# A change to a kernel

A Trainium2 kernel in raw Bass. Each change is traced through the code before it is run; then its result is given, and at the end why.

## The inputs

From the reference program:

~~~python
D_MODEL = 1024
BATCH = 1
SEQ = 512
DEPTH = 1
GRID_W = 64
CTX_LEN = 256
D_MIX = D_MODEL
RET_HEADS = 4
RET_WIDTH = D_MIX // 2
RET_DK = RET_WIDTH // RET_HEADS
RET_DV = RET_WIDTH // RET_HEADS
GLA_HEADS = 4
GLA_WIDTH = D_MIX - RET_WIDTH
GLA_DV = GLA_WIDTH // GLA_HEADS
GLA_DK = GLA_DV // 2
GLA_RANK = 16
GLA_GATE_NORM = 16.0
CHUNK = 64
ROPE_BASE = 10000.0
N_KEYS = 128
N_EXPERTS = N_KEYS * N_KEYS
PEER_HEADS = 8
PEER_TOPK = 16
PEER_DQ = 256
PEER_BLOCK = 128
N_MOD = 6
EPS = 1e-6
IN_SIZES = (RET_WIDTH, RET_WIDTH, RET_WIDTH, RET_WIDTH,
            GLA_HEADS * GLA_DK, GLA_HEADS * GLA_DK, GLA_WIDTH, GLA_WIDTH,
            GLA_RANK, GLA_RANK)
IN_COLS = sum(IN_SIZES)
F32 = jnp.float32
PLE_DIM = 256
D_MIX_2 = D_MODEL
CONV_WIDTH = D_MIX_2 // 2
CONV_HEADS = 8
POOL_WIDTH = D_MIX_2 - CONV_WIDTH
POOL_WINDOWS = (2, 4, 8, 16)
POOL_GROUP = POOL_WIDTH // len(POOL_WINDOWS)
IN_PROJ_WIDTH = 3 * CONV_WIDTH + POOL_WIDTH
CONV_K = 3
PEER_QDIM = 256
def setup_inputs(seed=0):
    out = dict(first_inputs(seed))
    for name, value in second_inputs(seed + 1).items():
        if name != "x":
            out[name + "_2"] = value
    return out
def setup_inputs(seed=0):
    import zlib
    import numpy as np
    out = dict(_drawn_inputs(seed))
    spreads = {}
    factors = {'norm1_w': 2.829,
     'gla_gk_bias_f': 3.721,
     'gla_gk_bias_b': 3.542,
     'g_ple_2': 7.811,
     'norm2_w': 2.708}
    for name, (base, spread) in spreads.items():
        noise = np.random.default_rng([zlib.crc32(name.encode()), seed]).standard_normal(out[name].shape)
        drawn = base * np.exp(spread * noise) if base else spread * noise
        out[name] = __import__('jax').numpy.asarray(drawn.astype(out[name].dtype))
    for name, factor in factors.items():
        out[name] = (out[name] * factor).astype(out[name].dtype)
    return out
~~~

## The kernel

This version passes the check below. Parts that the changes do not touch are left out, as marked.

~~~python
import numpy as np
from contextlib import ExitStack
import concourse.bass as bass
from concourse import mybir
P = 128
F32 = mybir.dt.float32
U32 = mybir.dt.uint32
ALU = mybir.AluOpType
ACT = mybir.ActivationFunctionType
AX_X = mybir.AxisListType.X
D = 1024
KT = D // P
L = 512
TT = L // P
# ... lines 15 to 25 left out
CW = 512
RING = 3
FWD, BWD = 0, 1
PH = 8
TOPK = 16
NKEYS = 128
PQ = PH * 2 * P
# ... lines 33 to 62 left out
CHUNK_LAST_JOB.update({("w_mod", CW * i): ("mod", i) for i in range(4)})
CHUNK_LAST_JOB.update({("w_mod", CW * i): ("modT", i) for i in range(6, 10)})
SUMMED_CHUNKS = (6, 7, 8, 9, 4, 5, 10, 11)
for _n in range(2):
    CHUNK_LAST_JOB.update({("w_mod", CW * (4 + _n)): ("g1", _n), ("w_mod", CW * (10 + _n)): ("g2", _n),
# ... lines 68 to 95 left out
STATS = ([("n1", t) for t in range(TT)] + [("nf", t) for t in range(TT - 1)] + [("gm", t) for t in range(TT - 1)]
         + [("nf", TT - 1), ("gm", TT - 1)] + [("gf", t) for t in range(TT)] + [("gp", t) for t in range(TT)]
         + [("fin", t) for t in range(TT)])
DIAGS = [s for s in STATS if s[0] not in ("nf", "fin")]
# ... lines 100 to 102 left out
        self.bank, self.before, self.turn, self.last_in = [], [], 0, {}
    def add(self, name, who, bank=None):
        if bank is None:
            bank, self.turn = self.turn, (self.turn + 1) % 8
        self.bank.append(bank)
        self.before.append(self.last_in.get(bank))
        self.last_in[bank] = len(self.names)
        self.names.append(name)
        self.who.append(who)
        self.total[who] += 1
        self.rank.append(self.total[who])
# ... lines 114 to 117 left out
def plan_jobs():
    jobs = PsumJobs()
    def tile(name, t, banks=(None, None), engines="AD"):
        for half, (who, bank) in enumerate(zip(engines, banks)):
            jobs.add(("nt", name, t, half), who, bank)
# ... lines 123 to 193 left out
            jobs.add(("kT", keys, g), "A")
        if keys == 0:
            jobs.add(("g2", 1), "D")
        jobs.add((name, 1, 0), "D")
        tile(norm, 0)
        jobs.add((name, 1, 1), "D", 6)
        for t in (2, 3):
            for n in range(2):
                jobs.add((name, t, n), "D", 2 + n)
            tile(norm, t - 1, (6, 7), "AD" if t == 2 else "AA")
        tile(norm, 3, (2, 3), "AA")
    project_and_normalise("wo", 0, "n1")
    for t in range(TT):
        tile("gm", t, (6, 7) if t < TT - 1 else (0, 1))
    for j in range(4):
        jobs.add(("cc", j), "A", 4 + 2 * j if j < 2 else None)
        jobs.add(("cv", j), "D", 5 + 2 * j if j < 2 else None)
    for g in range(4):
        jobs.add(("pu", g), "A")
    for j in range(4):
        jobs.add(("cb", j), "D")
    for g in range(4):
        jobs.add(("py", g), "A")
# ... lines 217 to 230 stand in the diff
    with ExitStack() as ctx:
        def sb(name, shape, dt=F32):
            return ctx.enter_context(nc.sbuf_tensor(name, shape, dt))
        def sem(name):
            return ctx.enter_context(nc.semaphore(name))
        X = sb("X", [P, TT, D])
        hT = sb("hT", [P, KT, L])
        ring = sb("ring", [P, RING * KT * CW])
        const = sb("const", [P, N_CONST])
        row_a = sb("row_a", [P, D])
        row_b = sb("row_b", [P, D])
        cols = sb("cols", [P, N_VEC])
        silu = sb("silu", [P, KT, 2])
        mod = sb("mod", [P, 6 * KT, 2])
        gain = sb("gain", [P, 3, KT])
        stat = sb("stat", [P, 4, TT + TC])
        tstat = sb("tstat", [P, 4, TT])
        hstat = sb("hstat", [P, 4, 2 * TT * HEADS])
        lg = sb("lg", [P, 4, 8])
        chunk_dec = sb("chunk_dec", [P, 4, TT])
        SCR = 25600
        scr = sb("scr", [P, SCR])
        banks = ctx.enter_context(nc.psum_tensor("banks", [P, 8 * 512], F32))
# ... lines 254 to 302 left out
        mod_rows = at(row_b, 0, 2, CW)[0:2]
# ... lines 304 to 306 left out
        w_q = at(scr, 8192, KT, PQ)
# ... lines 308 to 320 left out
        neg_max = at(scr, o + 80, 1)
        exp_s = at(scr, o + 96, TOPK)
        exp_sum = at(scr, o + 112, 1)
        exp_inv = at(scr, o + 113, 1)
        gate = at(scr, o + 128, 2, TOPK)
        picked = at(scr, o + 160, 2, TOPK)
        idx_f = at(scr, o + 192, TOPK)
        dots = at(scr, o + 208, 2, TOPK)
        gelu = at(scr, o + 240, 2, TOPK)
        weight = at(scr, o + 272, 2, TOPK)
        tile_diag = at(scr, o + 384, 3, P)
        key_i = sb("key_i", [P, 2, TOPK], U32)
        pos_i = sb("pos_i", [P, TOPK], U32)
        pos_ab = sb("pos_ab", [P, 2, TOPK], U32)
        idx = sb("idx", [P, IDX_SLOTS, TOPK], U32)
        mix = at(scr, 4096, KT, L)
        w_in_2 = w_q
        z_pad = [at(scr, 514 * i, 514) for i in range(2)]
        u_pad = [at(scr, 1028 + 528 * i, 528) for i in range(2)]
        win = [at(scr, 2084 + 528 * i, 528) for i in range(2)]
        c_gate = at(const, C_COS, 2, L)
        inv_cnt = at(const, C_AHEAD, 4, L)
        pool_w = at(scr, 24576, 4, P)
# ... lines 344 to 350 stand in the diff
        emptied = {"A": sem("act_emptied"), "D": sem("dve_emptied")}
        ident_in, const_in, vec_in, x_in, ctx_in, lg_in = sem("ident_in"), sem("const_in"), sem("vec_in"), sem("x_in"), sem("ctx_in"), sem("lg_in")
        lr_in, row_a_in, row_b_in = sem("lr_in"), sem("row_a_in"), sem("row_b_in")
        gap_zeroed = sem("gap_zeroed")
        chunk_in = [sem(f"chunk_in{i}") for i in range(RING)]
        w_q_in, w_mix_in, w_proj_in, inv_in, pool_w_in, p_in, out_done = (sem("w_q_in"), sem("w_mix_in"), sem("w_proj_in"), sem("inv_in"), sem("pool_w_in"), sem("p_in"),
                                                     sem("out_done"))
        silu_done, mod_step, mod_sum, gains_done, keys_in = sem("silu_done"), sem("mod_step"), sem("mod_sum"), sem("gains_done"), sem("keys_in")
        sumsq, meansq, root, rstd, rows_scaled = sem("sumsq"), sem("meansq"), sem("root"), sem("rstd"), sem("rows_scaled")
        t_sq, t_mean, t_root, t_rstd, t_diag = sem("t_sq"), sem("t_mean"), sem("t_root"), sem("t_rstd"), sem("t_diag")
        x_new = sem("x_new")
        rotating, roped = sem("rotating"), sem("roped")
        lg_act, lg_step = sem("lg_act"), sem("lg_step")
        exps, mask_step = sem("exps"), sem("mask_step")
        ones_set = sem("ones_set")
        la_abs, la_exp, la_ln, la_done = sem("la_abs"), sem("la_exp"), sem("la_ln"), sem("la_done")
        rg_silu = sem("rg_silu")
        g_sub, g_exp, g_mul, kc_mul = sem("g_sub"), sem("g_exp"), sem("g_mul"), sem("kc_mul")
        state_half, p_masked = sem("state_half"), sem("p_masked")
        head_step, head_root, y_step, y_done = sem("head_step"), sem("head_root"), sem("y_step"), sem("y_done")
        wo_mul = sem("wo_mul")
        pads_zeroed, conv_step, pool_step, pooled = sem("pads_zeroed"), sem("conv_step"), sem("pool_step"), sem("pooled")
        ple_mul, out_ready = sem("ple_mul"), sem("out_ready")
# ... lines 374 to 378 left out
        q_done, q_copied, s_done, s_copied = sem("q_done"), sem("q_copied"), sem("s_done"), sem("s_copied")
# ... lines 380 to 387 left out
        def full(eng, *name):
            n = jobs.number(*name)
            eng.wait_ge(bank_ready, n + 1)
            return psum[jobs.bank[n]]
        def empty(eng, *name):
            n = jobs.number(*name)
            eng.wait_ge(emptied[jobs.who[n]], jobs.rank[n])
        def all_empty(eng, *last):
            for w, n in jobs.upto(jobs.number(*last) + 1).items():
                eng.wait_ge(emptied[w], n)
# ... lines 398 to 404 left out
        def _(sp):
            wide = {"w_mod": a["w_mod"][0], "w_in": a["w_in"][0], "w_out": a["w_out"][0],
                    "w_o_2": a["w_o_2"][0]}
            def load_chunk(n):
                name, c0 = CHUNKS[n]
                if n >= RING:
                    chunk_read(sp, n - RING)
                s = chunk_in[n % RING]
                if name in wide:
                    sp.dma_start(chunk(n), wide[name].rearrange("(k p) n -> p k n", p=P)[:, :, c0:c0 + CW]).then_inc(s, 16)
                else:
                    raw = at(ring, (n % RING) * KT * CW, 2 * PH, P)
                    sp.dma_start(raw, a["sub_keys_2"][0].rearrange("h s n d -> n (h s) d")).then_inc(s, 16)
            for name, rows in VEC:
# ... lines 419 to 421 left out
                sp.dma_start(vrows[VEC_AT[name]:VEC_AT[name] + rows, :],
                             flat.rearrange("(r p) -> r p", p=P)).then_inc(vec_in, 16)
            sp.dma_start(ident, consts[:, C_IDENT:C_IDENT + P]).then_inc(ident_in, 16)
            for n in range(RING):
                load_chunk(n)
            sp.dma_start(X[:, :, :], a["x"][0].rearrange("(t p) d -> p t d", p=P)).then_inc(x_in, 16)
            sp.dma_start(xc, a["ctx"][0].rearrange("(t p) d -> p t d", p=P)).then_inc(ctx_in, 16)
            sp.dma_start(lg[:, 0, 0:4], a["ret_decay_f"][0].partition_broadcast(P)).then_inc(lg_in, 16)
            sp.dma_start(lg[:, 0, 4:8], a["ret_decay_b"][0].partition_broadcast(P)).then_inc(lg_in, 16)
            load_chunk(3)
            sp.dma_start(const[:, P:], consts[:, P:]).then_inc(const_in, 16)
            load_chunk(4)
            sp.wait_ge(gap_zeroed, 2)
            for d in (FWD, BWD):
                sp.dma_start(w_lr[:, :, 32 * d:32 * d + RANK],
                             a["w_in"][0].rearrange("(k p) n -> p k n", p=P)[:, :, W_LR + RANK * d:W_LR + RANK * (d + 1)]
                             ).then_inc(lr_in, 16)
                up, bias = (a["gla_gk_up_f"], a["gla_gk_bias_f"]) if d == FWD else (a["gla_gk_up_b"], a["gla_gk_bias_b"])
                sp.dma_start(gk_up[32 * d:32 * d + RANK, 256 * d:256 * (d + 1)], up[0]).then_inc(lr_in, 16)
                sp.dma_start(gk_up[32 * d + RANK:32 * d + RANK + 1, 256 * d:256 * (d + 1)], bias).then_inc(lr_in, 16)
            for n in (5, 6, 8, 7):
                load_chunk(n)
            for n in range(9, chunk_number("w_in", W_RG) + 1):
                load_chunk(n)
            sp.wait_ge(head_step, 2 * TT)
            sp.dma_start(row_a[:, :], a["b_mod"][0, 2 * D:3 * D].partition_broadcast(P)).then_inc(row_a_in, 16)
            sp.dma_start(row_b[:, :], a["b_mod"][0, 5 * D:6 * D].partition_broadcast(P)).then_inc(row_b_in, 16)
            for n in range(chunk_number("w_mod", CW * 5), chunk_number("w_out") + 1):
                load_chunk(n)
            load_chunk(chunk_number("w_out", CW))
            load_chunk(chunk_number("w_mod", CW * 11))
            full(sp, "yT", KT - 1)
            sp.dma_start(raw_keys[:, :, 0, :], a["peer_k1"][0].rearrange("h n d -> n h d")).then_inc(keys_in, 16)
            sp.dma_start(raw_keys[:, :, 1, :], a["peer_k2"][0].rearrange("h n d -> n h d")).then_inc(keys_in, 16)
# ... lines 456 to 467 stand in the diff
                load_chunk(n)
# ... lines 469 to 477 stand in the diff
                sp.dma_start(out[0, t * P:(t + 1) * P, :], X[:, t, :]).then_inc(out_done, 16)
            sp.wait_ge(out_done, 16 * TT)
        @block.gpsimd
        def _(pool):
            nc.gpsimd.memset(w_lr[:, :, :], 0.0).then_inc(gap_zeroed, 1)
            nc.gpsimd.memset(gk_up, 0.0).then_inc(gap_zeroed, 1)
            def sum_chunks(which):
                for c in which:
                    n, i = chunk_number("w_mod", CW * c), SUMMED_CHUNKS.index(c)
                    pool.wait_ge(chunk_in[n % RING], 16 * (n // RING + 1))
                    w = chunk(n)
                    nc.gpsimd.tensor_tensor(w, w, silu[:, :, 0:1].to_broadcast([P, KT, CW]), ALU.mult).then_inc(mod_step, 1)
                    for step, half in enumerate((4, 2, 1)):
                        pool.wait_ge(mod_step, 3 * i + step + 1)
                        nc.gpsimd.tensor_tensor(w[:, 0:half, :], w[:, 0:half, :], w[:, half:2 * half, :], ALU.add
                                                ).then_inc(mod_step if half > 1 else mod_sum, 1)
            pool.wait_ge(silu_done, 1)
            sum_chunks(SUMMED_CHUNKS[:6])
            for h in range(HEADS):
                for d in (FWD, BWD):
                    empty(pool, "gs", h, d)
                    v = g_p[2 * h + d]
                    sign = 1 if d == FWD else -1
# ... lines 501 to 503 left out
            def gathers(layer, table_u, table_v, last_projection):
# ... lines 505 to 527 left out
                full(pool, *last_projection)
# ... lines 529 to 538 left out
        def _(pe):
# ... lines 540 to 553 left out
            def tile_rows(name, t):
                i = DIAGS.index((name, t))
                pe.wait_ge(t_diag, i + 1)
                for half in range(2):
                    o = begin("nt", name, t, half)
                    for k in range(4):
                        c0 = (4 * half + k) * P
                        last = mm(o[:, k * P:(k + 1) * P], X[:, t, c0:c0 + P], tile_diag[:, i % 3, :], 0, 1)
                    last.then_inc(bank_ready, 1)
# ... lines 563 to 773 left out
            def peer(layer, raw_keys, name, w, norm, beside):
                def scores(n, h, first=False):
                    q, s = psum[4 + h % 2][:, 0:2 * P], psum[4 + h % 2][:, 2 * P:4 * P]
                    if not first:
                        pe.wait_ge(s_copied, n - 1)
                    for half in range(2):
                        for k in range(KT):
                            c0 = (2 * h + half) * P
                            last = mm(q[:, half * P:(half + 1) * P], w_q[:, k, c0:c0 + P], x_cur[:, k, :], k, KT)
                    last.then_inc(q_done, 1)
# ... lines 784 to 822 left out
                tile_rows(norm, 0)
                all_empty(pe, "nt", norm, 0, 1)
                pe.wait_ge(w_q_in, 16 * (2 * layer + 1))
                pe.wait_ge(x_cur_set, layer * TT + 1)
                scores(layer * TT * PH, 0, first=True)
                block_rows()
                scores(layer * TT * PH + 1, 1, first=True)
                project(name, 1, w, (1,))
                for t in (2, 3):
                    project(name, t, w)
                    tile_rows(norm, t - 1)
                tile_rows(norm, 3)
                all_empty(pe, "nt", norm, 3, 1)
                with pe.Fori(0, TT - 1) as b:
                    token_block(b + layer * TT, True)
                token_block(TT - 1 + layer * TT, False, beside)
            w = [use_chunk("w_out", CW * n) for n in range(2)]
            empty(pe, "yT", KT - 2)
            empty(pe, "yT", KT - 1)
            def mix_products(o, c0, tokens):
                for k in range(KT):
                    last = mm(o[:, tokens], w_in_2[:, k, c0:c0 + P], hT[:, k, tokens], k, KT)
                return last
            def mix_cols(name, j, c0):
# ... lines 847 to 853 stand in the diff
                empty(pe, "nt", "gm", TT - 2, 0)
                empty(pe, "nt", "gm", TT - 2, 1)
                for name, j, c0 in which:
                    mix_products(psum[jobs.bank[jobs.number(name, j)]], c0, early)
            beside = {2 + t: (lambda t=t: tile_rows("gm", t)) for t in range(TT - 1)}
            beside[PH - 3] = lambda: early_products(begun[:2])
            beside[PH - 1] = lambda: early_products(begun[2:])
            peer(0, raw_keys.rearrange("p h s d -> p (h s) d"), "wo", w, "n1", beside)
            tile_rows("gm", TT - 1)
            all_empty(pe, "nt", "gm", TT - 1, 1)
            for name, j, c0 in begun:
# ... lines 865 to 877 stand in the diff
                pe.wait_ge(pooled, g + 1)
                mm(o[:, :], pool_w[:, g, :], mix[:, 4 + g, :], 0, 1).then_inc(bank_ready, 1)
            empty(pe, "cb", 3)
            empty(pe, "py", 3)
            w = [use_chunk("w_o_2", CW * n) for n in range(2)]
            def p_cols():
                pe.wait_ge(p_in, 16)
                for k in range(2):
                    o = begin("pT", k)
# ... lines 887 to 921 stand in the diff
                o = full(act, *name)
                n = int(np.prod(dst.shape[1:]))
                src = o[0:dst.shape[0], 0:n]
                if len(dst.shape) == 3:
                    src = src.rearrange("p (a b) -> p a b", b=dst.shape[2])
                return nc.scalar.activation(dst, src, ACT.Copy, scale=scale)
            def squares(tiles):
                for t, (rows, junk) in enumerate(tiles):
                    act.wait_ge(x_in if t < TT else ctx_in, 16)
                    nc.scalar.activation(junk, rows, ACT.Square, accum_out=stat[:, 0, t:t + 1]).then_inc(sumsq, 1)
                act.wait_ge(meansq, 1)
                nc.scalar.activation(stat[:, 2, :], stat[:, 1, :], ACT.Sqrt).then_inc(root, 1)
            def tile_square(name, t):
                nc.scalar.activation(hT[:, :, t * P:(t + 1) * P], X[:, t, :].rearrange("p (k d) -> p k d", d=P), ACT.Square,
                                     accum_out=tstat[:, 0, t:t + 1]).then_inc(t_sq, 1)
            def tile_root(name, t):
                act.wait_ge(t_mean, STATS.index((name, t)) + 1)
                nc.scalar.activation(tstat[:, 2, t:t + 1], tstat[:, 1, t:t + 1], ACT.Sqrt).then_inc(t_root, 1)
            def tile_out(name, t, gains, shifts):
                for half in range(2):
                    if jobs.who[jobs.number("nt", name, t, half)] == "A":
                        o = full(act, "nt", name, t, half)
                        for j in range(4):
                            k = 4 * half + j
                            ins = nc.scalar.activation(hT[:, k, t * P:(t + 1) * P], o[:, j * P:(j + 1) * P], ACT.Identity,
                                                       bias=shifts(k), scale=gains(k))
                        ins.then_inc(emptied["A"], 1)
            def added(name, t):
                empty(act, name, t, 1)
# ... lines 951 to 978 left out
            for k in range(0, KT, 2):
                o = full(act, "norm", 0, k)
                nc.scalar.activation(hT[:, k, :], o[:, :], ACT.Identity, bias=mod[:, k, 0:1], scale=gain[:, 0, k:k + 1]
                                     ).then_inc(emptied["A"], 1)
            for k in range(0, KT, 2):
                o = full(act, "normc", k)
# ... lines 985 to 1001 left out
            for name, c0, n in (("lr", 0, L), ("lrc", L, LC)):
                o = full(act, name)
# ... lines 1004 to 1007 left out
            for t in range(TT + TC):
                o = full(act, "la", t)
# ... lines 1010 to 1023 left out
            for p in range(PAIRS):
                for d in (FWD, BWD):
                    i, last = 2 * p + d, P - 1 if d == FWD else 0
                    o = full(act, "cumc", p, d)
# ... lines 1028 to 1050 left out
            for t in range(TT):
                if t >= 2:
                    act.wait_ge(y_done, 1 + t - 1)
                o = full(act, "gg", t)
# ... lines 1055 to 1057 left out
            def peer(layer, gelu_func, name, norm, gains, shifts, beside):
                def rows_of(it, b):
                    nc.scalar.activation(x_cur, hT[:, :, bass.ds(b * P, P)], ACT.Copy).then_inc(x_cur_set, 1)
                def scores_out(n, h):
                    act.wait_ge(q_done, n + 1)
# ... lines 1063 to 1066 left out
                    nc.scalar.activation(score[:, h % 2, :, :].rearrange("p a b -> p (a b)"), psum[4 + h % 2][:, 2 * P:4 * P],
                                         ACT.Copy).then_inc(s_copied, 1)
# ... lines 1069 to 1086 left out
                def token_block(it, b, more, beside={}):
                    for h in range(1, PH):
                        if h == PH - 1 and more:
                            hold(act, q_done, it * PH + PH)
# ... lines 1091 to 1094 left out
                added(name, 0)
                tile_square(norm, 0)
                tile_root(norm, 0)
                for g in range(4):
                    copy_out(kT[:, 4 * g:4 * g + 4, :], "kT", layer, g).then_inc(emptied["A"], 1)
                tile_out(norm, 0, gains, shifts)
                empty(act, "nt", norm, 0, 0)
                empty(act, "nt", norm, 0, 1)
# ... lines 1103 to 1107 left out
                for t in (1, 2):
                    added(name, t)
                    tile_square(norm, t)
                    tile_root(norm, t)
                tile_out(norm, 1, gains, shifts)
                softmax_exp(n0 + 1)
                tile_out(norm, 2, gains, shifts)
                added(name, 3)
                tile_square(norm, 3)
                tile_root(norm, 3)
                tile_out(norm, 3, gains, shifts)
                all_empty(act, "nt", norm, 3, 1)
# ... lines 1120 to 1123 left out
            no_shift = lambda k: 0.0
            mix_gain = lambda k: col("g_mix_2", k)
            early = range(TT - 1)
            def first_squares():
                act.wait_ge(x_added, TT)
                act.wait_ge(x_cur_set, TT)
                for t in early:
                    tile_square("nf", t)
                for t in early:
                    tile_root("nf", t)
            def second_squares():
                act.wait_ge(x_new, TT - 1)
                for t in early:
                    tile_square("gm", t)
                for t in early:
                    tile_root("gm", t)
            beside = {1: first_squares, 2: second_squares}
            for t in early:
                beside[4 + t] = lambda t=t: tile_out("gm", t, mix_gain, no_shift)
            peer(0, ACT.Gelu, "wo", "n1", lambda k: gain[:, 2, k:k + 1], lambda k: mod[:, 3 * KT + k, 0:1], beside)
            act.wait_ge(x_added, 1 + TT)
            tile_square("nf", TT - 1)
            tile_root("nf", TT - 1)
            act.wait_ge(x_new, TT)
            tile_square("gm", TT - 1)
            tile_root("gm", TT - 1)
            tile_out("gm", TT - 1, mix_gain, no_shift)
            for j in range(4):
                if j >= 2:
                    empty(act, "cv", j - 2)
                copy_out(c_gate[:, j % 2, :], "cc", j).then_inc(emptied["A"], 1)
            act.wait_ge(pads_zeroed, 4)
            for g in range(4):
                if g >= 2:
                    act.wait_ge(pooled, g - 1)
                copy_out(u_pad[g % 2][:, PAD:PAD + L], "pu", g).then_inc(emptied["A"], 1)
            for g in range(4):
                copy_out(yT[:, 4 + g, :], "py", g, scale=col("pool_scale_2", g)).then_inc(emptied["A"], 1)
            def ple_squares():
                act.wait_ge(x_added, 2 * TT)
# ... lines 1164 to 1199 stand in the diff
            dve.sem_inc(u_used, SLOTS)
            dve.sem_inc(routed, 2)
            dve.sem_inc(x_added, 1)
            def scale_rows(tiles):
                dve.wait_ge(sumsq, len(tiles))
                V.tensor_scalar(stat[:, 1, :], stat[:, 0, :], 1.0 / D, EPS, ALU.mult, ALU.add).then_inc(meansq, 1)
                dve.wait_ge(root, 1)
                V.reciprocal(stat[:, 3, :], stat[:, 2, :]).then_inc(rstd, 1)
                dve.wait_ge(rstd, 1)
                for t, (src, dst) in enumerate(tiles):
                    V.tensor_scalar(dst, src, stat[:, 3, t:t + 1], None, ALU.mult).then_inc(rows_scaled, 1)
            def tile_mean(name, t):
                dve.wait_ge(t_sq, STATS.index((name, t)) + 1)
                V.tensor_scalar(tstat[:, 1, t:t + 1], tstat[:, 0, t:t + 1], 1.0 / D, EPS, ALU.mult, ALU.add).then_inc(t_mean, 1)
            def tile_rstd(name, t):
                s = STATS.index((name, t))
                dve.wait_ge(t_root, s + 1)
                V.reciprocal(tstat[:, 3, t:t + 1], tstat[:, 2, t:t + 1]).then_inc(t_rstd, 1)
                dve.wait_ge(t_rstd, s + 1)
                if (name, t) in DIAGS:
                    i = DIAGS.index((name, t))
                    if i >= 3:
                        full(dve, "nt", *DIAGS[i - 3], 1)
                    V.tensor_scalar(tile_diag[:, i % 3, :], ident, tstat[:, 3, t:t + 1], None, ALU.mult).then_inc(t_diag, 1)
            def tile_stats(name, t):
                tile_mean(name, t)
                tile_rstd(name, t)
            def tile_out(name, t, gains, shifts):
                o = full(dve, "nt", name, t, 1)
                for k in range(4):
                    dst, src = hT[:, 4 + k, t * P:(t + 1) * P], o[:, k * P:(k + 1) * P]
                    if shifts is None:
                        ins = V.tensor_scalar(dst, src, gains(4 + k), None, ALU.mult)
                    else:
                        ins = V.tensor_scalar(dst, src, gains(4 + k), shifts(4 + k), ALU.mult, ALU.add)
                ins.then_inc(emptied["D"], 1)
            def tile_final(name, t, weights, done):
                tile_rstd(name, t)
                V.scalar_tensor_tensor(X[:, t, :], X[:, t, :], tstat[:, 3, t:t + 1], weights, ALU.mult, ALU.mult
                                       ).then_inc(done, 1)
            def modulation(c):
                o = full(dve, "mod", c)
                if c >= 2:
                    full(dve, "modT", c - 2)
                V.tensor_copy(mod_rows[:, c % 2, :], o[0:2, :]).then_inc(emptied["D"], 1)
            def modulation_cols(c):
                o = full(dve, "modT", c)
# ... lines 1247 to 1249 left out
            def summed_cols(c):
                o = full(dve, "modT", c)
# ... lines 1252 to 1255 left out
            o = full(dve, "cols")
            V.tensor_copy(cols[:, :], o[:, 0:N_VEC]).then_inc(emptied["D"], 1)
# ... lines 1258 to 1279 left out
            for k in range(1, KT, 2):
                o = full(dve, "norm", 0, k)
                V.tensor_scalar(hT[:, k, :], o[:, :], gain[:, 0, k:k + 1], mod[:, k, 0:1], ALU.mult, ALU.add
                                ).then_inc(emptied["D"], 1)
            for k in range(1, KT, 2):
                o = full(dve, "normc", k)
                V.tensor_scalar(hTc[:, k, :], o[:, 0:LC], gain[:, 1, k:k + 1], mod[:, k, 1:2], ALU.mult, ALU.add
                                ).then_inc(emptied["D"], 1)
            def rope(name, first):
                for h in range(HEADS):
                    x = (rkT if name == "rk" else rqT)[:, h, :]
                    tmp = rot_tmp[:, h % 2, :]
                    o = full(dve, name + "rot", h)
                    V.tensor_tensor(tmp, o[:, :], sin_t, ALU.mult).then_inc(emptied["D"], 1)
# ... lines 1294 to 1311 left out
            for h in range(HEADS):
                if h >= 1:
                    full(dve, "ro", h - 1)
                dve.wait_ge(mask_step, 3 * h + 3)
                for j in range(TT + TC):
                    o = full(dve, "rs", h, j)
# ... lines 1318 to 1321 left out
                    V.tensor_tensor(r_p[:, j, :], o[:, :], m, ALU.mult).then_inc(emptied["D"], 1)
# ... lines 1323 to 1327 left out
            def gate_row(name, n, row, bias_in):
                dve.wait_ge(bias_in, 16)
                o, r = full(dve, name, n), row[:, n * CW:(n + 1) * CW]
                V.tensor_tensor(r, o[:, :], r, ALU.add).then_inc(emptied["D"], 1)
# ... lines 1332 to 1350 left out
            for t in range(TT + TC):
                o = full(dve, "la", t)
                dve.wait_ge(la_abs, t + 1)
                V.tensor_scalar(la[:, t, :], o[:, :], 0.0, 1.0 / GATE_NORM, ALU.min, ALU.mult).then_inc(emptied["D"], 1)
# ... lines 1355 to 1363 left out
            for t in range(1, TT, 2):
                o = full(dve, "gv", t)
                V.tensor_copy(gv[:, t, :], o[:, :]).then_inc(emptied["D"], 1)
            head_roots(0)
            o = full(dve, "gvc", 1)
            V.tensor_copy(gvc[:, 1, :], o[:, :]).then_inc(emptied["D"], 1)
# ... lines 1370 to 1372 left out
            for p in range(PAIRS):
                for d in (FWD, BWD):
                    i = 2 * p + d
                    mid, last = (P // 2 - 1, P - 1) if d == FWD else (P // 2, 0)
                    o = full(dve, "cum", p, d)
                    if i >= 1:
                        full(dve, "kdT", (i - 1) // 2, (i - 1) % 2)
                    V.tensor_copy(G, o[:, :]).then_inc(emptied["D"], 1)
# ... lines 1381 to 1393 left out
                    o = full(dve, "s0", p, d)
                    V.tensor_copy(state[0:64, i, c, :], o[0:64, 0:DV]).then_inc(state_half, 1)
                    V.tensor_copy(state[64:128, i, c, :], o[64:128, DV:2 * DV]).then_inc(emptied["D"], 1)
                    for s in range(TT - 1):
                        to = c + 1 if d == FWD else c - 1
                        o = full(dve, "up", p, d, s)
# ... lines 1400 to 1418 left out
            gate_row("g2", 0, row_b, row_b_in)
# ... lines 1420 to 1426 left out
            for k in range(1, KT, 2):
                o = full(dve, "yT", k)
                V.tensor_copy(yT[:, k, :], o[:, :]).then_inc(emptied["D"], 1)
            empty(dve, "g1", 1)
            dve.wait_ge(gains_done, 3)
            def peer(layer, name, norm, gains, shifts, beside):
                def add_projection(t, halves=(0, 1)):
                    for n in halves:
                        o, x = full(dve, name, t, n), X[:, t, n * CW:(n + 1) * CW]
# ... lines 1436 to 1438 left out
                        V.tensor_tensor(x, o[:, :], x, ALU.add).then_inc(emptied["D"], 1)
                def route(n, h):
# ... lines 1441 to 1446 left out
                    hold(dve, s_copied, n + 1)
# ... lines 1448 to 1493 left out
                def softmax(n, h):
# ... lines 1495 to 1497 left out
                    V.tensor_scalar(gate[:, h % 2, :], exp_s, exp_inv, None, ALU.mult).then_inc(route_step, 1)
# ... lines 1499 to 1504 left out
                def weights(n, h):
                    dve.wait_ge(gelu_done, n + 1)
                    V.tensor_tensor(weight[:, h % 2, :], gelu[:, h % 2, :], gate[:, h % 2, :], ALU.mult).then_inc(weighted, 1)
                def add_output(it, b):
                    dve.wait_ge(v_used, it * (PH * TOPK) + (PH * TOPK + V_CREDIT))
                    if layer == 0:
                        V.tensor_tensor(peer_sum, peer_sum, row_b[:, :], ALU.mult).then_inc(sum_scaled, 1)
# ... lines 1512 to 1534 left out
                if layer == 0:
                    gate_row("g2", 1, row_b, row_b_in)
                add_projection(1, (0,))
                tile_out(norm, 0, gains, shifts)
# ... lines 1539 to 1546 left out
                tile_out(norm, 1, gains, shifts)
# ... lines 1548 to 1557 left out
            early = range(TT - 1)
            mix_gain = lambda k: col("g_mix_2", k)
            def early_final():
                for t in early:
                    tile_mean("nf", t)
                dve.wait_ge(row_a_in, 32)
                for t in early:
                    tile_final("nf", t, row_a[:, :], x_new)
            def early_diagonals():
                for t in early:
                    tile_mean("gm", t)
                for t in early:
                    tile_rstd("gm", t)
            beside = {1: early_final, 2: early_diagonals}
            for t in early:
                beside[4 + t] = lambda t=t: tile_out("gm", t, mix_gain, None)
            peer(0, "wo", "n1", lambda k: gain[:, 2, k:k + 1], lambda k: mod[:, 3 * KT + k, 0:1], beside)
            tile_mean("nf", TT - 1)
            tile_final("nf", TT - 1, row_a[:, :], x_new)
            tile_stats("gm", TT - 1)
            tile_out("gm", TT - 1, mix_gain, None)
            dve.wait_ge(pads_zeroed, 4)
            for j in range(4):
                z, y = z_pad[j % 2], mix[:, j, :]
                empty(dve, "cc", j)
                o = full(dve, "cv", j)
                V.tensor_tensor(z[:, 1:1 + L], o[:, :], c_gate[:, j % 2, :], ALU.mult).then_inc(emptied["D"], 1)
                empty(dve, "cv", j)
                V.tensor_scalar(y, z[:, 0:L], col("conv_w_2", j), None, ALU.mult).then_inc(conv_step, 1)
                for tap in (1, 2):
                    dve.wait_ge(conv_step, 3 * j + tap)
                    V.scalar_tensor_tensor(y, z[:, tap:tap + L], col("conv_w_2", 4 * tap + j), y, ALU.mult, ALU.add
                                           ).then_inc(conv_step, 1)
            dve.wait_ge(inv_in, 16)
            steps = 0
            for g, w in enumerate(WINDOWS):
                empty(dve, "pu", g)
                src, n, span, dst = u_pad[g % 2], L + 2 * PAD, 1, 0
                while span < w:
                    n -= span
                    V.tensor_tensor(win[dst][:, 0:n], src[:, 0:n], src[:, span:span + n], ALU.add).then_inc(pool_step, 1)
                    steps += 1
                    dve.wait_ge(pool_step, steps)
                    src, dst, span = win[dst], 1 - dst, 2 * span
                y = mix[:, 4 + g, :]
                V.tensor_tensor(y, src[:, PAD - w // 2:PAD - w // 2 + L], inv_cnt[:, g, :], ALU.mult).then_inc(pool_step, 1)
                steps += 1
                dve.wait_ge(pool_step, steps)
                V.tensor_tensor(y, y, u_pad[g % 2][:, PAD:PAD + L], ALU.subtract).then_inc(pooled, 1)
            full(dve, "cb", 3)
            dve.wait_ge(conv_step, 12)
            for j in range(4):
# ... lines 1610 to 1637 stand in the diff
           "g_ffn_2", "w_q_2", "sub_keys_2", "expert_u_2", "expert_v_2", "g_ple_2", "w_ple_gate_2", "w_ple_proj_2",
           "g_final_2"]
def kernel(**inputs):
    import concourse.bacc as bacc
    from concourse.bass_utils import run_bass_kernel_spmd
    nc = bacc.Bacc("TRN2", target_bir_lowering=False, num_devices=1)
    arrays = {f"in_{n}": np.ascontiguousarray(inputs[n]) for n in _INPUTS}
    arrays["shape_tables"], arrays["inverse_counts"] = shape_constants()
    aps = {n: nc.dram_tensor(n, v.shape, F32, kind="ExternalInput").ap() for n, v in arrays.items()}
    out = nc.dram_tensor("out", (1, L, D), F32, kind="ExternalOutput").ap()
    build(nc, {n: aps[f"in_{n}"] for n in _INPUTS}, aps["shape_tables"], aps["inverse_counts"], out)
    r = run_bass_kernel_spmd(nc, [arrays], core_ids=[0])
    return r.results[0]["out"]
~~~

## The check

Each version is built for the chip and then run in the instruction-level simulator with its race detector on. The run must end, and the outputs must be finite and agree with the reference within bounds. A version can fail by a data race, a semaphore race, a deadlock, NaN or inf, wrong values, a read of memory that it has not written, or a refusal by the build. The simulator fills memory that was never written with NaN and refuses most reads of bytes that still belong to an earlier tile.

## Change 1, to the kernel above

~~~diff
--- before.py
+++ after.py
@@ -217,14 +217,23 @@
     project_and_normalise("wo2", 1, "gf")
     for t in range(TT - 1):
         tile("gp", t, (6, 7))
+    def gates(t):
+        for n in range(2):
+            jobs.add(("gate", t, n), "A", 6 + n)
+    def products(t):
+        for n in range(2):
+            jobs.add(("pp", t, n), "D", 4 + n)
+    gates(0)
     for k in range(2):
-        jobs.add(("pT", k), "A", 6 + k)
-    for t in range(TT):
-        if t == TT - 1:
-            tile("gp", t, (0, 1))
-        for n in range(2):
-            jobs.add(("gate", t, n), "A", 4 + 2 * n)
-            jobs.add(("pp", t, n), "D", 5 + 2 * n)
+        jobs.add(("pT", k), "A", 4 + k)
+    products(0)
+    gates(1)
+    products(1)
+    gates(2)
+    products(2)
+    tile("gp", TT - 1, (0, 1))
+    gates(3)
+    products(3)
     return jobs
 def build(nc, a, consts, inv_counts, out):
     jobs = plan_jobs()
@@ -344,7 +353,7 @@
         w_ple, w_proj = w_q[:, :, 0:D], w_q[:, 0:2, D:2 * D]
         p_rows = w_q[:, 2, D:2 * D].rearrange("p (t d) -> p t d", d=256)
         pT = w_q[:, 3, D:2 * D].rearrange("p (k t) -> p k t", t=L)
-        ple_gate = w_q[:, 4, D:2 * D].rearrange("p (n c) -> p n c", c=CW)
+        ple_gate = w_q[:, 4:8, D:2 * D].rearrange("p t (n c) -> p t n c", c=CW)
         def col(name, k, n=1):
             return cols[:, VEC_AT[name] + k:VEC_AT[name] + k + n]
         bank_ready = sem("bank_ready")
@@ -456,12 +465,13 @@
             sp.dma_start(w_q, a["peer_w_q"][0].rearrange("(k p) n -> p k n", p=P)).then_inc(w_q_in, 16)
             all_empty(sp, "wo", TT - 1, 1)
             sp.dma_start(row_a[:, :], a["norm_f_w"].partition_broadcast(P)).then_inc(row_a_in, 16)
-            sp.wait_ge(q_done, TT * PH)
+            sp.wait_ge(q_done, TT * PH - PH // 2)
             w_in_2_rows = a["w_in_2"][0].rearrange("(k p) n -> p k n", p=P)
-            sp.dma_start(w_in_2[:, :, CW:3 * CW], w_in_2_rows[:, :, CW:3 * CW]).then_inc(w_q_in, 16)
+            sp.dma_start(w_in_2[:, :, 0:2 * CW], w_in_2_rows[:, :, CW:3 * CW]).then_inc(w_q_in, 16)
             sp.wait_ge(x_added, 1 + TT)
-            for g in (3, 0):
-                sp.dma_start(w_in_2[:, :, g * CW:(g + 1) * CW], w_in_2_rows[:, :, g * CW:(g + 1) * CW]).then_inc(w_mix_in, 16)
+            for g, source in ((2, 3), (3, 0)):
+                sp.dma_start(w_in_2[:, :, g * CW:(g + 1) * CW], w_in_2_rows[:, :, source * CW:(source + 1) * CW]
+                             ).then_inc(w_mix_in, 16)
             sp.dma_start(inv_cnt, inv_counts.partition_broadcast(P)).then_inc(inv_in, 16)
             sp.dma_start(pool_w, a["pool_w_2"][0].rearrange("g c d -> c g d")).then_inc(pool_w_in, 16)
             for n in range(chunk_number("w_o_2"), len(CHUNKS)):
@@ -469,9 +479,10 @@
             sp.dma_start(row_b[:, :], a["g_final_2"].partition_broadcast(P)).then_inc(row_b_in, 16)
             full(sp, "cb", 3)
             sp.dma_start(w_q, a["w_q_2"][0].rearrange("(k p) n -> p k n", p=P)).then_inc(w_q_in, 16)
+            sp.wait_ge(q_done, 2 * TT * PH - PH // 2)
+            sp.dma_start(w_ple, a["w_ple_gate_2"][0].rearrange("(k p) n -> p k n", p=P)).then_inc(w_q_in, 16)
             sp.wait_ge(q_done, 2 * TT * PH)
             sp.dma_start(p_rows, a["p_2"][0, 0].rearrange("(t p) d -> p t d", p=P)).then_inc(p_in, 16)
-            sp.dma_start(w_ple, a["w_ple_gate_2"][0].rearrange("(k p) n -> p k n", p=P)).then_inc(w_q_in, 16)
             sp.dma_start(w_proj, a["w_ple_proj_2"][0].rearrange("(k p) n -> p k n", p=P)).then_inc(w_proj_in, 16)
             for t in range(TT):
                 sp.wait_ge(out_ready, t + 1)
@@ -847,7 +858,7 @@
                 o = begin(name, j)
                 mix_products(o, c0 + j * P, slice(0, L)).then_inc(bank_ready, 1)
             early, late = slice(0, L - P), slice(L - P, L)
-            begun = [("cc", 0, CW), ("cv", 0, 2 * CW), ("cc", 1, CW + P), ("cv", 1, 2 * CW + P)]
+            begun = [("cc", 0, 0), ("cv", 0, CW), ("cc", 1, P), ("cv", 1, CW + P)]
             def early_products(which):
                 pe.wait_ge(w_q_in, 32)
                 pe.wait_ge(s_copied, TT * PH)
@@ -865,13 +876,13 @@
                 mix_products(begin(name, j), c0, late).then_inc(bank_ready, 1)
             pe.wait_ge(x_added, 1 + TT)
             for j in range(2, 4):
-                mix_cols("cc", j, CW)
-                mix_cols("cv", j, 2 * CW)
+                mix_cols("cc", j, 0)
+                mix_cols("cv", j, CW)
             pe.wait_ge(w_mix_in, 32)
             for g in range(4):
-                mix_cols("pu", g, 3 * CW)
+                mix_cols("pu", g, 2 * CW)
             for j in range(4):
-                mix_cols("cb", j, 0)
+                mix_cols("cb", j, 3 * CW)
             pe.wait_ge(pool_w_in, 16)
             for g in range(4):
                 o = begin("py", g)
@@ -887,35 +898,45 @@
                     for t in range(TT):
                         last = nc.tensor.transpose(o[:, t * P:(t + 1) * P], p_rows[:, t, k * P:(k + 1) * P], ident)
                     last.then_inc(bank_ready, 1)
-            def gated(t):
+            def gates(t):
                 for n in range(2):
                     o = begin("gate", t, n)
                     for k in range(KT):
                         last = mm(o[:, :], hT[:, k, t * P:(t + 1) * P], w_ple[:, k, n * CW:(n + 1) * CW], k, KT)
                     last.then_inc(bank_ready, 1)
+            def products(t):
+                for n in range(2):
                     o = begin("pp", t, n)
                     for k in range(2):
                         last = mm(o[:, :], pT[:, k, t * P:(t + 1) * P], w_proj[:, k, n * CW:(n + 1) * CW], k, 2)
                     last.then_inc(bank_ready, 1)
-            def first_gated():
-                p_cols()
+            def first_gates():
                 pe.wait_ge(w_q_in, 64)
-                pe.wait_ge(w_proj_in, 16)
-                pe.wait_ge(s_copied, 2 * TT * PH)
                 empty(pe, "nt", "gp", 0, 0)
                 empty(pe, "nt", "gp", 0, 1)
+                gates(0)
+            def transpose_p():
+                pe.wait_ge(s_copied, 2 * TT * PH)
+                p_cols()
+            def second_gates():
+                pe.wait_ge(w_proj_in, 16)
                 empty(pe, "pT", 1)
-                gated(0)
-            beside = {2 + t: (lambda t=t: tile_rows("gp", t)) for t in range(TT - 1)}
-            beside[PH - 3] = first_gated
+                products(0)
+                empty(pe, "nt", "gp", 1, 0)
+                empty(pe, "nt", "gp", 1, 1)
+                gates(1)
+            beside = {1 + t: (lambda t=t: tile_rows("gp", t)) for t in range(TT - 1)}
+            beside.update({4: first_gates, 5: transpose_p, 6: second_gates})
             peer(1, at(ring, (chunk_number("keys_2") % RING) * KT * CW, 2 * PH, P), "wo2", w, "gf", beside)
+            products(1)
             empty(pe, "nt", "gp", TT - 2, 0)
             empty(pe, "nt", "gp", TT - 2, 1)
-            for t in range(1, TT):
-                if t == TT - 1:
-                    tile_rows("gp", t)
-                    all_empty(pe, "nt", "gp", t, 1)
-                gated(t)
+            gates(2)
+            products(2)
+            tile_rows("gp", TT - 1)
+            all_empty(pe, "nt", "gp", TT - 1, 1)
+            gates(3)
+            products(3)
         @block.scalar
         def _(act):
             def copy_out(dst, *name, scale=1.0):
@@ -1164,36 +1185,36 @@
                 act.wait_ge(x_cur_set, 2 * TT)
                 for t in early:
                     tile_square("gp", t)
+                for t in early:
+                    tile_root("gp", t)
             ple_gain = lambda k: col("g_ple_2", k)
-            beside = {1: ple_squares, 2: lambda: [tile_root("gp", t) for t in early]}
-            for t in early:
-                beside[4 + t] = lambda t=t: tile_out("gp", t, ple_gain, no_shift)
-            def p_out():
-                tile_out("gp", TT - 2, ple_gain, no_shift)
+            def gates(t):
+                for n in range(2):
+                    o = full(act, "gate", t, n)
+                    nc.scalar.activation(ple_gate[:, t, n, :], o[:, :], ACT.Sigmoid).then_inc(emptied["A"], 1)
+            def first_gates():
+                gates(0)
                 for k in range(2):
                     copy_out(pT[:, k, :], "pT", k).then_inc(emptied["A"], 1)
-            def gates(t):
-                for n in range(2):
-                    if t >= 1:
-                        empty(act, "pp", t - 1, n)
-                    o = full(act, "gate", t, n)
-                    nc.scalar.activation(ple_gate[:, n, :], o[:, :], ACT.Sigmoid).then_inc(emptied["A"], 1)
-            beside[6] = p_out
-            beside[7] = lambda: gates(0)
+            beside = {1: ple_squares, 6: first_gates}
+            for t in early:
+                beside[3 + t] = lambda t=t: tile_out("gp", t, ple_gain, no_shift)
             peer(1, ACT.Gelu_apprx_tanh, "wo2", "gf", lambda k: col("g_ffn_2", k), no_shift, beside)
+            gates(1)
             act.wait_ge(x_added, 1 + 2 * TT)
             tile_square("gp", TT - 1)
             tile_root("gp", TT - 1)
-            for t in range(1, TT):
+            for t in range(2, TT):
                 if t == TT - 1:
                     tile_out("gp", t, ple_gain, no_shift)
                 gates(t)
-                added("pp", t - 1)
-                tile_square("fin", t - 1)
-                tile_root("fin", t - 1)
-            added("pp", TT - 1)
-            tile_square("fin", TT - 1)
-            tile_root("fin", TT - 1)
+                added("pp", t - 2)
+                tile_square("fin", t - 2)
+                tile_root("fin", t - 2)
+            for t in range(TT - 2, TT):
+                added("pp", t)
+                tile_square("fin", t)
+                tile_root("fin", t)
         @block.vector
         def _(dve):
             V = nc.vector
@@ -1610,28 +1631,36 @@
                 o = full(dve, "cb", j)
                 V.tensor_tensor(yT[:, j, :], o[:, :], mix[:, j, :], ALU.mult).then_inc(emptied["D"], 1)
             ple_gain = lambda k: col("g_ple_2", k)
-            beside = {1: lambda: [tile_mean("gp", t) for t in early], 2: lambda: [tile_rstd("gp", t) for t in early]}
-            for t in early:
-                beside[4 + t] = lambda t=t: tile_out("gp", t, ple_gain, None)
+            def ple_diagonals():
+                for t in early:
+                    tile_mean("gp", t)
+                for t in early:
+                    tile_rstd("gp", t)
             def add_gated(t):
                 for n in range(2):
                     empty(dve, "gate", t, n)
                     o, x = full(dve, "pp", t, n), X[:, t, n * CW:(n + 1) * CW]
-                    V.tensor_tensor(o[:, :], o[:, :], ple_gate[:, n, :], ALU.mult).then_inc(ple_mul, 1)
+                    V.tensor_tensor(o[:, :], o[:, :], ple_gate[:, t, n, :], ALU.mult).then_inc(ple_mul, 1)
                     dve.wait_ge(ple_mul, 2 * t + n + 1)
                     V.tensor_tensor(x, o[:, :], x, ALU.add).then_inc(emptied["D"], 1)
-            beside[7] = lambda: add_gated(0)
+            def final(t):
+                tile_mean("fin", t)
+                tile_final("fin", t, row_b[:, :], out_ready)
+            beside = {1: ple_diagonals}
+            for t in early:
+                beside[3 + t] = lambda t=t: tile_out("gp", t, ple_gain, None)
             peer(1, "wo2", "gf", lambda k: col("g_ffn_2", k), None, beside)
             tile_stats("gp", TT - 1)
+            add_gated(0)
+            add_gated(1)
             dve.wait_ge(row_b_in, 32)
-            for t in range(1, TT):
-                if t == TT - 1:
-                    tile_out("gp", t, ple_gain, None)
-                add_gated(t)
-                tile_mean("fin", t - 1)
-                tile_final("fin", t - 1, row_b[:, :], out_ready)
-            tile_mean("fin", TT - 1)
-            tile_final("fin", TT - 1, row_b[:, :], out_ready)
+            final(0)
+            add_gated(2)
+            final(1)
+            tile_out("gp", TT - 1, ple_gain, None)
+            add_gated(3)
+            final(2)
+            final(3)
 _INPUTS = ["x", "c", "ctx", "c_ctx", "w_mod", "b_mod", "norm1_w", "norm2_w", "w_in", "ret_decay_f", "ret_decay_b",
            "gla_gk_up_f", "gla_gk_bias_f", "gla_gk_up_b", "gla_gk_bias_b", "w_out", "peer_w_q", "peer_k1", "peer_k2",
            "peer_down", "peer_up", "norm_f_w", "p_2", "g_mix_2", "w_in_2", "conv_w_2", "pool_w_2", "pool_scale_2", "w_o_2",
~~~

### Trace

1. Hunks in order.
   - Job plan: gates get banks 6/7, `pT` and `pp` banks 4/5; new order gate0, pT, pp0, gate1, pp1, gate2, pp2, gp3 (banks 0/1), gate3, pp3.
   - `ple_gate` grows to rows 4..7 of `w_q`, columns D:2D, indexed by t.
   - SP: the first `w_in_2` load waits `q_done` 28 and lands in columns 0:1024; the groups are renumbered; the `w_ple` load is issued after `q_done` 60.
   - PE: column offsets change; `gated` splits into `gates`/`products`; the beside slots become 1..6; the tail is reordered.
   - ACT: roots move into slot 1, `tile_out` to slots 3..5, first gates and `pT` to slot 6; the tail lags `fin` by two tiles.
   - DVE: diagonals in slot 1, `tile_out` in slots 3..5, `add_gated(0)` moves after `peer`; the tail is reordered.

2. Early loads: can they overwrite weights still in use? `scores` reads `c0 = (2 * h + half) * P`, so heads 0..3 read columns 0..1023. `last.then_inc(q_done, 1)` counts heads, and the Trainium skill's TensorE page says matmuls complete in program order. In layer 0 the last tile is n = 24..31; value 28 means heads 0..3 of it are finished. In layer 1, 60 means n = 56..59 are finished. Columns 0:1024 are then free in both cases, and both loads stay inside them.

3. Does a `w_q_in` wait become ambiguous? Values are 16 (peer 0), 32 (w_in_2), 48 (w_q_2), 64 (w_ple). Each load is issued after work that waited for the previous total: `q_done` 28 follows the wait on 16, `cb` 3 follows 32, `q_done` 60 follows 48. No two loads are in flight together on it.

4. Column map. Source CW:3CW sits at 0:2CW, so `cc` at 0 and `cv` at CW are right. `(2, 3), (3, 0)` puts source group 3 at 2CW (`pu`) and source group 0 at 3CW (`cb`). The `begun` entries are 0, CW, P, CW+P. Consistent.

5. Job order against each engine. PE issues gate0 (slot 4), pT (5), pp0 and gate1 (6), then pp1, gate2, pp2, gp3, gate3, pp3: the plan's order. ACT empties gp0..2, gate0, pT, gate1, gate2, gp3 half 0, gate3. DVE empties gp halves, pp0, pp1, pp2, gp3 half 1, pp3. Both rank orders agree with the plan.

6. Buffers in `w_q`, columns D:2D: rows 0..1 `w_proj`, row 2 `p_rows`, row 3 `pT`, rows 4..7 `ple_gate`. Disjoint. ACT writes `ple_gate[:, 0]` in slot 6 while heads 4..7 once read those bytes. The ordering needs `scores_out` of head 7 ahead of the slot 6 call; so does the wait on `pT`, whose transposes wait `s_copied` 64. The body lines 1091 to 1094 are left out, so this place stays undecided by print.

7. Slot distance. PE rows move from slots 2..4 to 1..3, ACT and DVE outputs from 4..6 to 3..5, diagonals from slot 2 to 1. All shift by one together, so PE slot 2 now needs ACT slot 3 as slot 3 needed slot 4. The PE body that calls slot 1 is left out.

8. Tail, traced by hand over the three engines after `peer`.
   - PE: products(1), gates(2), products(2), `tile_rows("gp", 3)`, `all_empty(pe, "nt", "gp", TT - 1, 1)`, gates(3), products(3).
   - ACT: gates(1), square/root gp3; t=2: gates(2), added pp0, square/root fin0; t=3: tile_out gp3, gates(3), added pp1, square/root fin1; then fin2, fin3.
   - DVE: stats gp3, add_gated(0), add_gated(1), final(0), add_gated(2), final(1), tile_out gp3, add_gated(3), final(2), final(3).

9. First part of the tail. DVE stats gp3 are met by ACT's square and root of gp3. add_gated(0) frees banks 4/5, products(1) runs, add_gated(1) follows. ACT's gates(2) is fed after gates(1) emptied banks 6/7. ACT squares fin0; DVE final(0) gives the mean, ACT the root, DVE the scaling. PE products(2) follow pp1's emptying; add_gated(2) finishes. All of this moves.

10. Next, DVE reaches `final(1)`: `dve.wait_ge(t_sq, STATS.index((name, t)) + 1)`. The indices: n1 4, nf 3, gm 3, nf+gm 2, gf 4, gp 4 make 20, so fin0 is 20 and fin1 is 21; the wait needs 22. ACT's squares up to fin0 make exactly 21. The 22nd is `tile_square("fin", t - 2)` at t=3, which stands after `gates(t)` for t=3.

11. Can ACT pass gates(3)? `o = full(act, "gate", t, n)` needs PE's gates(3). PE issues it only after `all_empty(pe, "nt", "gp", TT - 1, 1)`. `tile("gp", TT - 1, (0, 1))` uses the default engines "AD", so half 1 belongs to "D". Its only emptying is DVE's `tile_out("gp", TT - 1, ple_gain, None)`, which stands after `final(1)`.

12. Is there another source for any link? `t_sq` is incremented only in ACT's `tile_square` in the printed code, and every DVE job earlier in rank is already counted, so the "D" total stays one short of gp3 half 1. The circle is DVE final(1) → ACT square fin1 → ACT gates(3) → PE gates(3) → DVE tile_out gp3 → after DVE final(1). In the old tail, ACT squared fin1 at t=2, before gates(3), so DVE's mean of fin1 could be met; the added lag of one tile on ACT closes the circle, since DVE does not lag its `tile_out` past it the same way.

13. Weighing. The early loads, column map, job ranks and semaphore totals hold. The slot 6 order rests on unprinted lines and could itself only stop or race there. The tail cycle follows from printed lines alone and occurs on every schedule. The forecast is that the run will stop with DVE, ACT and PE waiting on each other, before tiles 1 to 3 of the output are written.

Verdict before the run: it deadlocks (chance of passing: 3 in 100).

### Result

The version deadlocked.

~~~text
DeadlockException: Deadlock detected!
simulate(): machine quiescent with 24 timeline(s) still parked — deadlock:
  core 0 I-11683: parked on SemWait { wait: SyncWait { sync_type: semaphore, id: 102, ant_name: Some("dve_emptied"), wait_mode: sem_ge_imm, wait_value: Some(132), wait_reg: None }, receive_overhead_ns: 12 }
  core 0 I-14282: parked on SemWait { wait: SyncWait { sync_type: semaphore, id: 100, ant_name: Some("bank_ready"), wait_mode: sem_ge_imm, wait_value: Some(259), wait_reg: None }, receive_overhead_ns: 8 }
  core 0 I-148: parked on SemWait { wait: SyncWait { sync_type: semaphore, id: 167, ant_name: Some("out_ready"), wait_mode: sem_ge_imm, wait_value: Some(2), wait_reg: None }, receive_overhead_ns: 0 }
  core 0 I-18109: parked on SemWait { wait: SyncWait { sync_type: semaphore, id: 133, ant_name: Some("t_sq"), wait_mode: sem_ge_imm, wait_value: Some(22), wait_reg: None }, receive_overhead_ns: 7 }
[cut]
~~~

## Trying a fix

Step 12 found it: DVE is parked in `final(1)` on `t_sq` 22. The `dve_emptied` 132 line fits PE's `all_empty` for gp3, `bank_ready` 259 fits ACT's gates(3), and `out_ready` 2 is SP's. Moving DVE's gp3 `tile_out` ahead of `final(1)` breaks the circle.

~~~diff
--- before.py
+++ after.py
@@ -1657,6 +1657,6 @@
             final(0)
             add_gated(2)
+            tile_out("gp", TT - 1, ple_gain, None)
             final(1)
-            tile_out("gp", TT - 1, ple_gain, None)
             add_gated(3)
             final(2)
~~~

After add_gated(2), DVE empties gp3 half 1; ACT empties half 0 after root fin0. PE can then issue gates(3), and ACT can square fin1 for `final(1)`. The later fin2 and fin3 waits follow pp2 and pp3. The D order pp2, gp3, pp3 and the STATS order stay unchanged. The main risk is a race that the deadlock hid, above all in slot 6 behind unprinted lines. Chance of passing: 88 in 100.

The patched version passed the check.

The run confirms that moving DVE's gp3 `tile_out` ahead of `final(1)` breaks the circle, and it showed no race behind it; the patched version was not run on a chip. The patch cures the fault. It gives up having `final(1)` before that `tile_out`. ACT's loop is another place: issuing both the square and the root of fin 1 before `gates(3)`, since `final(1)` waits on `t_root` as well as `t_sq`; that was not run. The slot 6 risk rested on left-out lines, and no run tested that hunk alone.

## Why change 1 failed

The rule comes from the code: on one in-order stream, no wait may need an increment that depends on a later instruction of that stream.

Before the change DVE also had tile 1's final ahead of the gp3 `tile_out`. The protection was ACT's loop, which squared fin `t - 1`, so fin 1 came at t=2, ahead of gate 3. The lag of two removed it.

A chip would hang too, since these are the program's own semaphore waits, and the Trainium skill's page "Debugging Trainium Hangs" names unsatisfiable waits as a cause; not run.

The trace in hindsight. Steps 10 to 12 decided it and hold, apart from the last clause of step 12: with ACT's new order kept, it was `final(1)` that had to come after `tile_out` on DVE, and a later `tile_out` would leave the circle closed. Step 6 left the slot 6 write of `ple_gate` undecided because body lines were left out, and step 7 likewise rested on an unprinted PE body. The patched version keeps both and passed the simulator's check with its race detector on, which shows no fault there in that run but does not prove either hunk alone.

To carry over. When a software-pipelined tail changes one engine's lag, walk every engine's order again: for each wait, check that the increment it needs does not depend, through the other engines, on an instruction placed later on the waiting engine.
